# A change to a kernel

A Trainium2 kernel in Tile for eight cores. Each change is traced through the code before it is run; then its result is given, and at the end why.

## The inputs

From the reference program:

~~~python
D_MODEL = 1024
BATCH = 1
SEQ = 256
DEPTH = 2
GRID_W = 64
CTX_LEN = 256
NA_HEADS = 8
NA_HEAD_DIM = 64
NA_WIDTH = NA_HEADS * NA_HEAD_DIM
NA_KR_MAX = 8
NA_KC = 16
SC_WIDTH = D_MODEL - NA_WIDTH
SC_CONV_W = 3
IN_WIDTH = 3 * NA_WIDTH + 3 * SC_WIDTH
CONF_CONV_W = 31
N_EXPERTS = 16
N_GROUPS = 4
EXPERTS_PER_GROUP = N_EXPERTS // N_GROUPS
TOP_K = 2
EXPERT_FF = 512
N_EVEN = (DEPTH + 1) // 2
N_ODD = DEPTH // 2
EPS = 1e-6
kernel_name = "hybrid_natten_shortconv_conformer_grouped_moe_dit"
SPLITS = [NA_WIDTH, 2 * NA_WIDTH, 3 * NA_WIDTH, 3 * NA_WIDTH + SC_WIDTH, 3 * NA_WIDTH + 2 * SC_WIDTH]
_drawn_inputs = setup_float32
def setup_float32(seed: int = 0) -> dict:
    key = jax.random.key(0)
    ks = iter(jax.random.split(key, 32))
    nrm = lambda shape, s: jax.random.normal(next(ks), shape, jnp.float32) * s
    d = D_MODEL
    return {
        "x": nrm((BATCH, SEQ, d), 1.0),
        "c": nrm((BATCH, d), 1.0),
        "ctx": nrm((BATCH, CTX_LEN, d), 1.0),
        "c_ctx": nrm((d,), 1.0),
        "norm1_g": 1.0 + nrm((DEPTH, d), 0.02),
        "norm2_g": 1.0 + nrm((DEPTH, d), 0.02),
        "w_mod": nrm((DEPTH, d, 6 * d), 0.5 * d ** -0.5),
        "b_mod": nrm((DEPTH, 6 * d), 0.02),
        "na_w_in": nrm((N_EVEN, d, IN_WIDTH), d ** -0.5),
        "na_rpb": nrm((N_EVEN, NA_HEADS, 2 * NA_KR_MAX - 1, 2 * NA_KC - 1), 0.02),
        "sc_conv_w": nrm((N_EVEN, SC_CONV_W, SC_WIDTH), SC_CONV_W ** -0.5),
        "ab_w_out": nrm((N_EVEN, d, d), d ** -0.5),
        "cf_pw1_w": nrm((N_ODD, d, 2 * d), d ** -0.5),
        "cf_pw1_b": nrm((N_ODD, 2 * d), 0.02),
        "cf_dw_w": nrm((N_ODD, CONF_CONV_W, d), CONF_CONV_W ** -0.5),
        "cf_dw_b": nrm((N_ODD, d), 0.02),
        "cf_ln_g": 1.0 + nrm((N_ODD, d), 0.02),
        "cf_ln_b": nrm((N_ODD, d), 0.02),
        "cf_pw2_w": nrm((N_ODD, d, d), d ** -0.5),
        "cf_pw2_b": nrm((N_ODD, d), 0.02),
        "router_w": nrm((d, N_EXPERTS), d ** -0.5),
        "router_b": nrm((N_EXPERTS,), 0.01),
        "moe_w1": nrm((DEPTH, N_EXPERTS, d, EXPERT_FF), d ** -0.5),
        "moe_w3": nrm((DEPTH, N_EXPERTS, d, EXPERT_FF), d ** -0.5),
        "moe_w2": nrm((DEPTH, N_EXPERTS, EXPERT_FF, d), EXPERT_FF ** -0.5),
        "final_g": 1.0 + nrm((d,), 0.02),
    }
def setup_float32(seed=0):
    import zlib
    import numpy as np
    out = dict(_drawn_inputs(seed))
    spreads = {}
    factors = {'na_rpb': 64.0,
     'cf_pw1_b': 5.407,
     'cf_ln_g': 16.992,
     'cf_ln_b': 7.218,
     'cf_pw2_b': 13.894,
     'final_g': 8.093}
    for name, (base, spread) in spreads.items():
        noise = np.random.default_rng([zlib.crc32(name.encode()), seed]).standard_normal(out[name].shape)
        drawn = base * np.exp(spread * noise) if base else spread * noise
        out[name] = __import__('jax').numpy.asarray(drawn.astype(out[name].dtype))
    for name, factor in factors.items():
        out[name] = (out[name] * factor).astype(out[name].dtype)
    return out
def setup_inputs():
    return {k: jnp.asarray(v).astype(jnp.bfloat16) for k, v in setup_float32(0).items()}
~~~

## The kernel

This version passes the check below. Parts that the changes do not touch are left out, as marked.

~~~python
import numpy as np
import ml_dtypes
import concourse.bass as bass
from concourse import mybir
from concourse.expressions import smax, smin
BF = mybir.dt.bfloat16
F32 = mybir.dt.float32
I32 = mybir.dt.int32
ALU = mybir.AluOpType
AF = mybir.ActivationFunctionType
AX = mybir.AxisListType
RG = [list(range(8))]
EPS = 1e-6
D = 1024
CAP = 128
def input_shard_spec():
    a = ("core_a", "core_b", "hbm")
    return {
        "na_rpb": (None, a, None, None),
        "sc_conv_w": (None, None, a),
        "ab_w_out": (None, None, a),
        "cf_dw_w": (None, None, a),
        "cf_dw_b": (None, a),
        "cf_pw2_w": (None, None, a),
        "cf_pw2_b": (None, a),
    }
def host_consts():
    ident = np.eye(128, dtype=np.float32)
    flip = np.zeros((128, 128), np.float32)
    for r in range(2):
        for w in range(64):
            flip[r * 64 + 63 - w, r * 64 + w] = 1.0
    upper = np.triu(np.ones((128, 128), np.float32), 1)
    ones = np.ones((128, 128), np.float32)
    cols = np.arange(64)
# ... lines 36 to 38 left out
    v01 = np.tile(valid, (2, 4))
    vneg = (v01 - 1.0) * 30000.0
    upper = upper + 1024.0 * ident
    iota = np.tile(np.arange(128, dtype=np.float32), (128, 1))
    bf = np.concatenate([ident, flip, upper, ones, v01, vneg, iota], axis=1)
    return bf.astype(ml_dtypes.bfloat16)
def kernel(tc, ins, outs):
    nc = tc.nc
    V, S, G, T, SP = nc.vector, nc.scalar, nc.gpsimd, nc.tensor, nc.sync
    pid = nc.partition_id()
    cbf_d = nc.inline_tensor(host_consts(), name="kconst_bf")
    with tc.sbuf_pool(name="sb", bufs=1) as p, tc.psum_pool(name="pa", bufs=4) as pa, \
            tc.psum_pool(name="pb", bufs=2) as pb, tc.psum_pool(name="pss", bufs=2) as pss:
        def bank(pool, tag, dt=F32):
            return pool.tile([128, 512 if dt == F32 else 1024], dt, name=tag + ("f" if dt == F32 else "h"), tag=tag)
        def A4(dt=F32):
            return bank(pa, "a", dt)
        def B2(dt=F32):
            return bank(pb, "b", dt)
        def SM(dt=F32):
            return bank(pss, "s", dt)
        shared = {"abR": "R1", "pay4R": "R1", "pay8R0": "R1", "sq": "sq", "sq4": "sq", "sq5": "sq", "sq8": "sq",
                  "pay5R": "payR", "tg": "PT", "gcs": "rbc", "us": "sgm", "early_a": "w1_1", "early_b": "w3_1", "early_c": "w2_1"}
        def sb(shape, dt, name):
            base = name[2:] if name[:2] in ("M0", "M1", "O0", "O1") and name[2:] != "x1" else name
            return p.tile(shape, dt, name=name, tag=shared.get(base, base))
        def wait_for(dma, inst):
            tc.add_manual_dep(dma.ins, inst.ins.name, mybir.DependencyInfo(mybir.DependencyClass.Sync, mybir.DependencyReason.DATA), reason="load window")
# ... lines 67 to 84 left out
        SP.dma_start(out=xin[:, 0:2, :], in_=ins["x"][0].rearrange("(i p) d -> p i d", p=128))
        SP.dma_start(out=wmA, in_=ins["w_mod"][0].rearrange("(k p) n -> p k n", p=128)[:, :, bass.ds(pid * 256, 256)])
        SP.dma_start(out=xin[:, 2:4, :], in_=ins["ctx"][0].rearrange("(i p) d -> p i d", p=128))
        pr1 = sb([128, 128], BF, "pr1")
# ... lines 89 to 92 left out
        for rr in range(2):
            SP.dma_start(out=brow[rr * 64:rr * 64 + 64], in_=bass.AP(tensor=rp.tensor, offset=(5 - rr) * 31 - 48, ap=[[1, 64], [1, 219]]))
        pr3 = sb([64, 128], BF, "pr3")
        V.memset(pr3[:], 0.0)
# ... lines 97 to 101 left out
        small = [(pr3[60:63, 64:128], ins["sc_conv_w"][0]), (pr3[28:44, 0:64], dw[0:31:2, 0:64]), (pr3[28:43, 64:128], dw[1:31:2, 0:64]),
                 (pr3[44:59, 0:64], dw[1:31:2, 64:128]), (pr3[44:60, 64:128], dw[0:31:2, 64:128]),
                 (pr3[0:8, :], ins["cf_ln_g"].rearrange("a (k d) -> (a k) d", d=128)), (pr3[8:16, :], ins["cf_ln_b"].rearrange("a (k d) -> (a k) d", d=128)),
                 (pr3[16:24, :], ins["final_g"].rearrange("(k d) -> k d", d=128)), (pr3[24:25, :], ins["cf_pw1_b"][0:1, bass.ds(pid * 128, 128)]),
                 (pr3[25:26, :], ins["cf_pw1_b"][0:1, bass.ds(pid * 128 + 1024, 128)]), (pr3[26:27, :], ins["cf_dw_b"][0:1, :]), (pr3[27:28, :], ins["cf_pw2_b"][0:1, :])]
        small += [(rwo[:], ins["router_w"][bass.ds(pid * 128, 128), :]), (rbr[:], ins["router_b"].rearrange("(a e) -> a e", a=1))]
        for o, i_ in small[0:6]:
            G.dma_start(out=o, in_=i_)
# ... lines 110 to 117 left out
        def load_projections(gate):
            def load(o, i_):
                wait_for(SP.dma_start(out=o, in_=i_), gate)
            def projection(s):
                load(win[:, :, s, :], ins["na_w_in"][0].rearrange("(k p) n -> p k n", p=128)[:, :, bass.ds(s * 512 + pid * 64, 64)])
            projection(0)
            projection(1)
# ... lines 125 to 127 left out
            wmb = ins["w_mod"][0].rearrange("(k p) n -> p k n", p=128)
            big = [(wmB[:, h * 4:h * 4 + 4], wmb[:, h * 4:h * 4 + 4, bass.ds(pid * 512 + 2048, 512)]) for h in range(2)]
            big += [(wout[0:64], ins["ab_w_out"][0][0:512].rearrange("(k p) n -> p k n", p=64)), (wout[64:128], ins["ab_w_out"][0][512:1024].rearrange("(k p) n -> p k n", p=64))]
            for o, i_ in big:
# ... lines 132 to 134 left out
        def weight(nm, l):
            if (nm, l) not in moe_w:
                moe_w[nm, l] = sb([128, 2, 4, 1024] if nm == "w2" else [128, 2, 8, 512], BF, f"{nm}_{l}")
            return moe_w[nm, l]
        wmC = sb([128, 8, 768], BF, "wmC")
        pw1 = sb([128, 8, 256], BF, "pw1")
        pw2 = sb([128, 8, 128], BF, "pw2")
        def ex(name, l, e):
            t = ins[name][l]
            return t[bass.ds(pid + 8 * e, 1)].rearrange("a r n -> (a r) n").rearrange("(k p) n -> p k n", p=128)
        def up_chunk(l, e, hf, j, k0=0, k1=8):
            sn = ("w1", "w3")[j]
            nm = "moe_" + sn
            return lambda: SP.dma_start(out=weight(sn, l)[:, e, k0:k1, hf * 256:hf * 256 + 256], in_=ex(nm, l, e)[:, k0:k1, hf * 256:hf * 256 + 256])
        def dn_chunk(l, e, n):
            return lambda: SP.dma_start(out=weight("w2", l)[:, e, :, n * 512:n * 512 + 512], in_=ex("moe_w2", l, e)[:, :, n * 512:n * 512 + 512])
        def moe_chunks(l):
            return [up_chunk(l, e, hf, j) for e in range(2) for hf in range(2) for j in range(2)] + [dn_chunk(l, e, n) for e in range(2) for n in range(2)]
        wm1 = ins["w_mod"][1].rearrange("(k p) n -> p k n", p=128)
        pwv = ins["cf_pw1_w"][0].rearrange("(k p) n -> p k n", p=128)
        c_mod1 = lambda: SP.dma_start(out=wmC[:, :, 0:256], in_=wm1[:, :, bass.ds(pid * 256, 256)])
        c_mod2 = [(lambda h: lambda: SP.dma_start(out=wmC[:, h * 4:h * 4 + 4, 256:768], in_=wm1[:, h * 4:h * 4 + 4, bass.ds(pid * 512 + 2048, 512)]))(h) for h in range(2)]
        c_pw1 = [(lambda h: lambda: SP.dma_start(out=pw1[:, :, h * 128:h * 128 + 128], in_=pwv[:, :, bass.ds(pid * 128 + h * 1024, 128)]))(h) for h in (1, 0)]
        c_pw2 = lambda: SP.dma_start(out=pw2[:], in_=ins["cf_pw2_w"][0].rearrange("(k p) n -> p k n", p=128))
        m0, m1c = moe_chunks(0), moe_chunks(1)
        half = [up_chunk(1, 0, 1, 1, k0, k0 + 4) for k0 in (0, 4)]
        plan = [m0[0:1], m0[1:3], m0[3:12] + [c_mod1] + c_pw1, [], c_mod2 + [c_pw2] + m1c[0:2], m1c[2:3] + half[0:1], half[1:2] + m1c[4:5], m1c[5:], []]
        def window(i, inst):
            for f in plan[i]:
                d = f()
                if inst is not None:
                    wait_for(d, inst)
        ident = kb[:, 0:128]
        flip = kb[:, 128:256]
        upper = kb[:, 256:384]
        onesb = kb[:, 384:512]
        v01 = kb[:, 512:768]
        vneg = kb[:, 768:1024]
        iota = iota2 = kb[:, 1024:1152]
        kf = sb([128, 128], F32, "kf")
        V.tensor_copy(kf[:], ident)
        identf = kf[:]
        id2 = sb([128, 64], BF, "id2")
        V.tensor_tensor(id2[:], ident[:, 0:64], ident[:, 64:128], op=ALU.add)
        epst = sb([128, 1], F32, "epst")
        V.memset(epst[:], EPS)
        def exchange(pairs, pattern, mode, stream=None):
            with tc.collective(replica_groups=RG, shared_outs=[d for d, _ in pairs], sems=len(pairs), stream=stream) as cc:
                incs = [cc.remote_dma_broadcast_einops(d, s_, remote_sem=sem, **{mode: pattern}) for (d, s_), sem in zip(pairs, cc.sems)]
                for (d, _), sem, inc in zip(pairs, cc.sems, incs):
                    cc.wait_inc(sem, inc, acquire=[d])
        def allgather(*pairs, stream=None):
            exchange(pairs, "R p f -> S p R f", "repeat", stream)
        def alltoall(*pairs):
            exchange(pairs, "R p S f -> S p R f", "rearrange")
        gates, hooks = {}, {}
        def follow(inst, prev):
            tc.add_manual_dep(inst.ins, prev.ins.name, mybir.DependencyInfo(mybir.DependencyClass.NoSync, mybir.DependencyReason.SCHED_ONLY), reason="issue order")
            return inst
        def table(name, after):
            follow(S.preload_act_table_set(name), after)
        LNEXP, SILU = "natural_log_exp_and_others", "silu_and_others"
        def rstd_of(ss, n, name, scale=1.0 / D):
            ln = sb([128, n], F32, name + "_ln")
            S.activation(ln[:], ss, AF.Ln, bias=epst[:], scale=scale)
            rs = sb([128, n], F32, name + "_rs")
            hooks["exp"] = S.activation(rs[:], ln[:], AF.Exp, scale=-0.5)
            return rs
        def warm(n, prev, dst, cols=512):
            for _ in range(n):
                m = T.matmul(dst[:, 0:cols], zer[:, 0:128], zer[:, 0:cols], start=True, stop=True)
                if prev is not None:
                    follow(m, prev)
            return m
        wt = A4()
        warm(7, None, wt)
        ctp = SM(BF)
        ctt = T.transpose(ctp[:, 0:16], ct[:], ident[0:16, 0:16])
        cte = sb([128, 16], F32, "cte")
        hooks["cte"] = S.activation(cte[:], ctp[:, 0:16], AF.Exp, scale=-1.0)
        V.tensor_scalar(cte[:], cte[:], 1e30, 1.0, op0=ALU.min, op1=ALU.add)
        V.reciprocal(cte[:], cte[:])
        sT = sb([128, 8, 2], BF, "sT")
        hooks["sT"] = V.tensor_tensor(sT[:].rearrange("p k v -> p v k"), ctp[:, 0:16].rearrange("p (v k) -> p v k", v=2), cte[:].rearrange("p (v k) -> p v k", v=2), op=ALU.mult)
        def modmm(w, nb, v, name, c0=0, stream=None, prev=None, prevc=None):
            ps = SM()
            for b in range(nb):
                for k in range(8):
                    mm = T.matmul(ps[:, b * v:b * v + v], w[:, k, c0 + b * 128:c0 + b * 128 + 128], sT[:, k, 0:v], start=(k == 0), stop=(k == 7))
                    if prev is not None:
                        follow(mm, prev)
            hooks["gemv"] = mm
            loc = sb([128, nb * v], F32, name + "_l")
            gates[name] = V.tensor_copy(loc[:], ps[:, 0:nb * v])
            if prevc is not None:
                follow(gates[name], prevc)
            al = sb([128, 8, nb * v], F32, name + "_a")
# ... lines 232 to 239 left out
        qkx, qkc = B2(), B2()
        prp = SM(BF)
        lprp = follow(T.transpose(prp[:, 0:128], pr1[:], ident), warm(3, hooks["gemv"], qkx))
        prm = sb([128, 128], F32, "prm")
        prmc = S.copy(prm[:], prp[:, 0:128])
        def g1n(l):
            return prm[:, l * 8:l * 8 + 8]
        def g2n(l):
            return prm[:, 16 + l * 8:24 + l * 8]
        def bm(l, c):
            return prm[:, 32 + l * 48 + c * 8:40 + l * 48 + c * 8]
        ssx = sb([128, 4], F32, "ssx")
        def square(i, prev):
            if i % 2 == 0:
                q = S.activation(xn[:, i, :], xin[:, i, :], AF.Square, accum_out=ssx[:, i:i + 1])
            else:
                q = V.scalar_tensor_tensor(xn[:, i, :], xin[:, i, :], 1.0, xin[:, i, :], op0=ALU.mult, op1=ALU.mult, accum_out=ssx[:, i:i + 1])
            return follow(q, prev)
        def normx(i, prev):
            return follow(V.tensor_scalar(xn[:, i, :], xin[:, i, :], rsx[i // 2][:, i % 2:i % 2 + 1], None, op0=ALU.mult), prev)
# ... lines 260 to 270 left out
        sh1 = sb([128, 8, 2], F32, "sh1")
        hooks["A1"] = V.tensor_tensor(A1[:], mA[:, 8:16, :], bm(0, 1).unsqueeze(2).to_broadcast([128, 8, 2]), op=ALU.add)
        V.tensor_tensor(sh1[:], mA[:, 0:8, :], bm(0, 0).unsqueeze(2).to_broadcast([128, 8, 2]), op=ALU.add)
        lastA = V.scalar_tensor_tensor(A1[:], A1[:], 1.0, g1n(0).unsqueeze(2).to_broadcast([128, 8, 2]), op0=ALU.add, op1=ALU.mult)
        follow(hooks["A1"], q3)
        lastn = normx(3, normx(2, lastA))
        ordered = lprp
        def pe(inst):
            nonlocal ordered
            if ordered is not None:
                follow(inst, ordered)
            ordered = inst
            return inst
# ... lines 284 to 293 left out
        for v in range(2):
            for kk in range(2):
                ps = pst[v * 2 + kk]
                for k4 in range(4):
                    k = kk * 4 + k4
                    if kk == 1:
                        S.activation(hT[:, k, v * 256:v * 256 + 256], ps[:, k4 * 256:k4 * 256 + 256], AF.Identity, bias=sh1[:, k, v:v + 1], scale=A1[:, k, v:v + 1])
                    else:
                        lastv = follow(V.tensor_scalar(hT[:, k, v * 256:v * 256 + 256], ps[:, k4 * 256:k4 * 256 + 256], A1[:, k, v:v + 1], sh1[:, k, v:v + 1], op0=ALU.mult, op1=ALU.add), lastn)
        follow(V.tensor_copy(xo[:], xin[:, 0:2, bass.ds(pid * 128, 128)]), lastv)
        for k in range(8):
            pe(T.matmul(qkx[:, 0:256], win[:, k, 0:2, :].rearrange("p s c -> p (s c)"), hT[:, k, 0:256], start=(k == 0), stop=(k == 7)))
# ... lines 306 to 314 left out
        for t in range(2):
            w0 = brow[:, 62 - 62 * t:63 - 62 * t]
            braw = bass.AP(tensor=w0.tensor, offset=w0.offset, ap=[w0.ap[0], [31, 4], [1, 64]])
            G.tensor_tensor(bmask[:, t].rearrange("p (a b) -> p a b", a=4), braw, v01.rearrange("p (a b) -> p a b", a=4), op=ALU.mult)
            G.tensor_tensor(bmask[:, t], bmask[:, t], vneg, op=ALU.add)
        scs, nms = [A4(), A4()], []
        for t in range(2):
            pe(T.matmul(scs[t][:, 0:256], flip, bmask[:, t, :], start=True, stop=False))
            pe(T.matmul(scs[t][:, 0:256], qT[:, t * 128:t * 128 + 128], kT[:, 0:256], start=False, stop=True))
        for t in range(2):
            pe(T.matmul(scs[t][:, 256:512], qT[:, t * 128:t * 128 + 128], kT[:, 256:512], start=True, stop=True))
        for t in range(2):
            nm = sb([128, 1], F32, f"nm{t}")
            nms.append(nm)
            lastmax = V.tensor_reduce(nm[:], scs[t][:], axis=AX.X, op=ALU.max, negate=True)
        gh = A4()
        for k in range(8):
            pe(T.matmul(gh[:, 0:256], win[:, k, 4:6, :].rearrange("p s c -> p (s c)"), hT[:, k, 0:256], start=(k == 0), stop=(k == 7)))
        pr3p = SM(BF)
        lpe = pe(T.transpose(pr3p[:, 0:64], pr3[:], ident[0:64, 0:64]))
        pm3 = sb([128, 64], F32, "pm3")
# ... lines 336 to 341 left out
        for t in range(2):
            rsum = sb([128, 1], F32, f"rsum{t}")
            rsums.append(rsum)
            lexp = follow(S.activation(prob[:, t], scs[t][:], AF.Exp, bias=nms[t][:], accum_out=rsum[:]), lexp if t else vtc)
        gbp = A4()
        for k in range(8):
# ... lines 348 to 353 left out
        PT = sb([128, 4, 256], BF, "PT")
        def normalise(t):
            V.reciprocal(rsums[t][:], rsums[t][:])
            V.tensor_scalar(prob[:, t], prob[:, t], rsums[t][:], None, op0=ALU.mult)
            pt = A4(BF)
            for kt in range(4):
                pe(T.transpose(pt[:, kt * 128:kt * 128 + 128], prob[:, t, kt * 128:kt * 128 + 128], ident))
            return pt
        pts = [normalise(0)]
        vps = SM(BF)
        for i in range(2):
            pe(T.transpose(vps[:, i * 128:i * 128 + 128], vT[:, i * 128:i * 128 + 128], ident))
        vv = sb([128, 2, 2, 64], BF, "vv")
        vvc = follow(S.copy(vv[:].rearrange("p a b c -> p (a b c)"), vps[:, 0:256]), gcp)
        V.tensor_tensor(us[64:128, 1:257], gh[64:128, 0:256], gcs[64:128, :], op=ALU.mult)
        cap3 = SM()
        for j in range(3):
            T.matmul(cap3[64:128, 0:256], dsc[64:128, j, :], us[64:128, j:j + 256], start=(j == 0), stop=(j == 2))
# ... lines 372 to 377 left out
        for t in range(2):
            aps = SM()
            for kt in range(4):
                lpv = pe(T.matmul(aps[0:64, 0:128], vv[:, kt % 2, kt // 2, :], PT[:, kt, t * 128:t * 128 + 128], start=(kt == 0), stop=(kt == 3)))
# ... lines 382 to 386 left out
        xres = sb([128, 256], F32, "xres")
        xop = SM(BF)
        for i in range(2):
            T.transpose(xop[:, i * 128:i * 128 + 128], xo[:, i, :], ident)
        V.tensor_copy(xres[:], xop[:, 0:256])
        def biased(m, l, c, name):
            t = sb([128, 8], F32, name)
            V.tensor_tensor(t[:], m, bm(l, c), op=ALU.add)
            return t
        def own(t, name, prev=None):
            o = sb([128, 1], F32, name)
            c = V.tensor_copy(o[:], t[:, bass.ds(pid, 1)])
            if prev is not None:
                follow(c, prev)
            return o
        def scaled(m, l, c, g, name):
            t = biased(m, l, c, name)
            V.scalar_tensor_tensor(t[:], t[:], 1.0, g, op0=ALU.add, op1=ALU.mult)
            return t
        rwf = sb([128, 16], F32, "rwf")
        follow(V.tensor_copy(rwf[:], rwo[:]), p2)
        rbp = SM()
        T.matmul(rbp[:, 0:16], onesb[0:1, :], rbr[:], start=True, stop=True)
        rb = sb([128, 16], F32, "rb")
        V.tensor_copy(rb[:], rbp[:, 0:16])
        rbx = sb([128, 4, 4, 4], F32, "rbx")
        for g in range(4):
            V.tensor_tensor(rbx[:, g], rb[:, g * 4:g * 4 + 4].unsqueeze(1).to_broadcast([128, 4, 4]), dgm[:].rearrange("p (a b) -> p a b", a=4), op=ALU.add)
            V.tensor_tensor(rbx[:, g], rbx[:, g], rb[:, g * 4:g * 4 + 4].unsqueeze(2).to_broadcast([128, 4, 4]), op=ALU.add)
        def layer_consts(l, m, prev=None):
            n = f"L{l}"
            d = dict()
            def seq(inst):
                if d.get("last") is not None:
                    follow(inst, d["last"])
                d["last"] = inst
            d["last"] = prev
            def bias(c, nm):
                t = sb([128, 8], F32, nm)
                seq(V.tensor_tensor(t[:], m[:, (c - 2) * 8:(c - 2) * 8 + 8], bm(l, c), op=ALU.add))
                return t
            def pick(t, nm):
                o = sb([128, 1], F32, nm)
                seq(V.tensor_copy(o[:], t[:, bass.ds(pid, 1)]))
                return o
            g1, A2 = bias(2, n + "g1"), bias(4, n + "A2")
# ... lines 433 to 442 left out
            def token_bias(prev_pe, prev_v):
                cp = SM()
                for k in range(8):
                    mm = T.matmul(cp[:, 0:16], shh[:, k:k + 1].to_broadcast([128, 128]), rw[:, k, :], start=(k == 0), stop=(k == 7))
                    if prev_pe is not None:
                        follow(mm, prev_pe)
                ctok = sb([128, 16], F32, n + "ctok")
                c = V.tensor_copy(ctok[:], cp[:, 0:16])
                if prev_v is not None:
                    follow(c, prev_v)
                d["ctok"], d["gate"] = ctok, c
# ... lines 454 to 456 left out
        def diagonals(a, b, prev):
            for j in range(a, b):
                follow(V.tensor_scalar(dj[:, j, :], id2[:], pm3[:, 28 + j:29 + j], None, op0=ALU.mult), prev)
        def out_stage(l, yps, res, d, win_i):
# ... lines 461 to 464 left out
            for t in range(2):
# ... lines 466 to 468 left out
                V.tensor_scalar(xa[:, c], x1[:, c], d["A2o"][:], None, op0=ALU.mult)
            lp = SM()
            for i in range(2):
                T.matmul(lp[:, i * 17:i * 17 + 16], x1[:, i * 128:i * 128 + 128], d["arw"][:], start=True, stop=True)
                T.matmul(lp[:, i * 17 + 16:i * 17 + 17], sq[:, i * 128:i * 128 + 128], onesb[:, 0:1], start=True, stop=True)
            st = sb([128, 34], F32, n + "st")
            stc = V.tensor_copy(st[:], lp[:, 0:34])
            tp = SM(BF)
            for i in range(2):
                ltr = T.transpose(tp[:, i * 128:i * 128 + 128], xa[:, i * 128:i * 128 + 128], ident)
            d["token_bias"](ltr, stc)
            d["ltr"] = ltr
            pay = sb([128, 256], BF, n + "pay")
            rdy = d["rdy"] = S.copy(pay[:], tp[:, 0:256])
            stR = sb([128, 8, 34], F32, n + "stR")
            payR = sb([128, 8, 256], BF, n + "payR")
            allgather((stR[:], st[:]), (payR[:], pay[:]))
            window(win_i, d["gate"])
            return x1, payR, stR
        def moe(l, payR, stR, d, res, win_i, mid=None, late=None):
            n = f"M{l}"
            first = A4()
            if late is not None:
                late(d["ltr"], True)
            warm(16 if l == 0 else 15, d["ltr"], first)
            red = sb([128, 2, 17], F32, n + "red")
            stv = stR[:].rearrange("p r (i f) -> p i f r", i=2)
            first_red = V.reduce_sum(red[:, :, 16], stv[:, :, 16], axis=AX.X)
            rs = rstd_of(red[:, :, 16], 2, n + "rs")
            follow(V.reduce_sum(red[:, :, 0:16], stv[:, :, 0:16], axis=AX.X), first_red)
            lg = sb([128, 2, 16], F32, n + "lg")
            for i in range(2):
                V.scalar_tensor_tensor(lg[:, i], red[:, i, 0:16], rs[:, i:i + 1], d["ctok"][:], op0=ALU.mult, op1=ALU.add)
            sc = sb([128, 2, 16], F32, n + "sc")
            table(SILU, S.activation(sc[:], lg[:], AF.Exp, scale=-1.0))
            V.tensor_scalar(sc[:], sc[:], 1e30, 1.0, op0=ALU.min, op1=ALU.add)
            V.reciprocal(sc[:], sc[:])
            P = sb([128, 2, 4, 4, 4], F32, n + "P")
            scv = sc[:].rearrange("p i (g e) -> p (i g) e", g=4)
            Pv = P[:].rearrange("p i g a b -> p (i g) a b")
            V.tensor_tensor(Pv, scv.unsqueeze(2).to_broadcast([128, 8, 4, 4]), scv.unsqueeze(3).to_broadcast([128, 8, 4, 4]), op=ALU.add)
            Pf = P[:].rearrange("p i g a b -> p i (g a b)")
            V.tensor_tensor(Pf, Pf, rbx[:].rearrange("p g a b -> p (g a b)").unsqueeze(1).to_broadcast([128, 2, 64]), op=ALU.add)
            rm = sb([128, 2, 16], F32, n + "rm")
            V.reduce_max(rm[:].rearrange("p i e -> p (i e)"), P[:].rearrange("p i g a b -> p (i g a) b"), axis=AX.X)
            gm = sb([128, 2], F32, n + "gm")
            V.reduce_max(gm[:], rm[:], axis=AX.X)
            mko = sb([128, 2, 2], BF, n + "mko")
            cmp = V.tensor_tensor(mko[:].unsqueeze(3), rm[:].rearrange("p i (h r) -> p i h r", h=2)[:, :, :, bass.ds(pid, 1)],
                                  gm[:].unsqueeze(2).unsqueeze(3).to_broadcast([128, 2, 2, 1]), op=ALU.is_ge)
            mask = sb([128, 2, 16], BF, n + "mask")
            follow(V.tensor_tensor(mask[:], rm[:], gm[:].unsqueeze(2).to_broadcast([128, 2, 16]), op=ALU.is_ge), cmp)
            pp = SM()
            T.matmul(pp[:, 0:2], upper, mko[:, 0, :], start=True, stop=True)
            T.matmul(pp[:, 2:4], upper, mko[:, 1, :], start=True, stop=False)
            T.matmul(pp[:, 2:4], onesb, mko[:, 0, :], start=False, stop=True)
            T.matmul(pp[:, 4:6], onesb, mko[:, 0, :], start=True, stop=False)
            lpp = T.matmul(pp[:, 4:6], onesb, mko[:, 1, :], start=False, stop=True)
            cp = SM()
            for i in range(2):
                lcp = follow(T.matmul(cp[:, 0:16], onesb, mask[:, i], start=(i == 0), stop=(i == 1)), lpp)
            warm(3, lcp, first)
            ci = sb([1, 2], I32, n + "ci")
            top = sb([1, 1], I32, n + "top")
            pos = sb([128, 2, 2], F32, n + "pos")
            lpos = V.tensor_scalar(pos[:].rearrange("p i e -> p (i e)"), pp[:, 0:4], -1024.0, None, op0=ALU.add)
            sg = sb([128, 2, 2, 128], BF, n + "sg")
            ltop = follow(V.reduce_max(top[:], cp[0:1, 0:16], axis=AX.X), lpos)
            def select(e, prev):
                for i in range(2):
                    c = V.tensor_scalar(sg[:, i, e], iota, pos[:, i, e:e + 1], rs[:, i:i + 1], op0=ALU.is_equal, op1=ALU.mult)
                    prev = follow(c, prev) if prev is not None else c
                return prev
            follow(V.tensor_scalar(ci[:], pp[0:1, 4:6], 16.0, 128.0, op0=ALU.max, op1=ALU.min), select(0, ltop))
            hg = sb([128, 2, 8, 128], BF, n + "hg")
            act = sb([128, 2, 4, 128], BF, n + "act")
            yc = sb([128, 2, 1024], BF, n + "yc")
            gs = sb([128, 2, 2, 128], BF, n + "gs")
            gT = sb([128, 2, 256], BF, n + "gT")
            a2i = [sb([128, 8, 128], BF, n + f"a2i{t}") for t in range(2)]
            a2o = [sb([128, 8, 128], BF, n + f"a2o{t}") for t in range(2)]
            def gates(prev=None):
                ws = sb([128, 2, 16], F32, n + "ws")
                w = V.tensor_tensor(ws[:], mask[:], sc[:], op=ALU.mult)
                if prev is not None:
                    follow(w, prev)
                wsum = sb([128, 2], F32, n + "wsum")
                V.reduce_sum(wsum[:], ws[:], axis=AX.X)
                V.reciprocal(wsum[:], wsum[:])
                gt = sb([128, 2, 2], F32, n + "gt")
                V.tensor_tensor(gt[:].unsqueeze(3), ws[:].rearrange("p i (h r) -> p i h r", h=2)[:, :, :, bass.ds(pid, 1)],
                                wsum[:].unsqueeze(2).unsqueeze(3).to_broadcast([128, 2, 2, 1]), op=ALU.mult)
                return gt
            def second_pass():
                gt = gates()
                pos2 = sb([128, 2, 2], F32, n + "pos2")
                V.tensor_scalar(pos2[:], pos[:], -float(CAP), None, op0=ALU.add)
                tp2 = B2(BF)
                banks = [A4() for _ in range(3)]
                turn = iter(range(100))
                def A():
                    return banks[next(turn) % 3]
                for i in range(2):
                    for e in range(2):
                        V.tensor_scalar(sg[:, i, e], iota2, pos2[:, i, e:e + 1], rs[:, i:i + 1], op0=ALU.is_equal, op1=ALU.mult)
                        V.tensor_scalar(gs[:, i, e], iota2, pos2[:, i, e:e + 1], gt[:, i, e:e + 1], op0=ALU.is_equal, op1=ALU.mult)
                        T.transpose(tp2[:, e * 256 + i * 128:e * 256 + i * 128 + 128], gs[:, i, e], ident)
                V.tensor_copy(gT[:].rearrange("p e t -> p (e t)"), tp2[:, 0:512])
                for kk in range(4):
                    pg = A()
                    for k2 in range(2):
                        for i in range(2):
                            T.matmul(pg[:, k2 * 256:k2 * 256 + 256], payR[:, kk * 2 + k2, i * 128:i * 128 + 128], sg[:, i].rearrange("p e s -> p (e s)"), start=(i == 0), stop=(i == 1))
                    for k2 in range(2):
                        k = kk * 2 + k2
                        V.tensor_scalar(hg[:, :, k], pg[:, k2 * 256:k2 * 256 + 256].rearrange("p (e s) -> p e s", e=2), d["sh2"][:, k:k + 1], None, op0=ALU.add)
                for e in range(2):
                    p1, p3 = A(), A()
                    for k in range(8):
                        T.matmul(p1[:], hg[:, e, k], weight("w1", l)[:, e, k], start=(k == 0), stop=(k == 7))
                    for k in range(8):
                        T.matmul(p3[:], hg[:, e, k], weight("w3", l)[:, e, k], start=(k == 0), stop=(k == 7))
                    for hf in range(2):
                        c = slice(hf * 256, hf * 256 + 256)
                        si = sb([128, 256], F32, n + f"si{hf}")
                        S.activation(si[:], p1[:, c], AF.Silu)
                        V.tensor_tensor(yc[:, e, c], si[:], p3[:, c], op=ALU.mult)
                    pt = tp2
                    for f in range(4):
                        T.transpose(pt[:, f * 128:f * 128 + 128], yc[:, e, f * 128:f * 128 + 128], ident)
                    V.tensor_copy(act[:, e].rearrange("p f s -> p (f s)"), pt[:, 0:512])
                    for nn in range(2):
                        pd = A()
                        for f in range(4):
                            T.matmul(pd[:], act[:, e, f], weight("w2", l)[:, e, f, nn * 512:nn * 512 + 512], start=(f == 0), stop=(f == 3))
                        V.tensor_copy(yc[:, e, nn * 512:nn * 512 + 512], pd[:])
                for kk in range(4):
                    pd = A()
                    for k2 in range(2):
                        k = kk * 2 + k2
                        for e in range(2):
                            T.matmul(pd[:, k2 * 256:k2 * 256 + 256], yc[:, e, k * 128:k * 128 + 128], gT[:, e], start=(e == 0), stop=(e == 1))
                    for t in range(2):
                        V.tensor_copy(a2i[t][:, kk * 2:kk * 2 + 2], pd[:].rearrange("p (k t c) -> p k t c", k=2, t=2)[:, :, t])
                alltoall((hg[:, 0], a2i[0][:]), (hg[:, 1], a2i[1][:]))
                part = A()
                for r in range(8):
                    T.matmul(part[:, 0:256], ident, hg[:, :, r], start=(r == 0), stop=(r == 7))
                lres = V.scalar_tensor_tensor(res[:], part[:, 0:256], d["g2o"][:], res[:], op0=ALU.mult, op1=ALU.add)
                if late is not None:
                    late(None, False)
                select(0, lres)
                V.tensor_copy(ci[:], ci[:])
            most = nc.values_load(top[0:1, 0:1], min_val=0, max_val=256)
            with tc.If(most > CAP, preferred_fallthrough_block=False):
                second_pass()
            lsel = select(1, None)
            shape = [T.shape_register(2 * l + e) for e in range(2)]
            def gather(e):
                parts = [(0, 2, V), (2, 4, S), (4, 6, V), (6, 8, V)] if e == 0 else [(0, 4, V), (4, 8, S)]
                for k0, k1, eng in parts:
                    ps = first if e + k0 == 0 else A4()
                    for k in range(k0, k1):
                        for i in range(2):
                            c = (k - k0) * 128
                            lastg = T.matmul(ps[:, c:c + 128], payR[:, k, i * 128:i * 128 + 128], sg[:, i, e], start=(i == 0), stop=(i == 1))
                    if eng is V:
                        nk = k1 - k0
                        hooks["hg"] = V.tensor_tensor(hg[:, e, k0:k1], ps[:, 0:nk * 128].rearrange("p (a b) -> p a b", a=nk), d["sh2"][:, k0:k1].unsqueeze(2).to_broadcast([128, nk, 128]), op=ALU.add)
                    else:
                        for k in range(k0, k1):
                            S.activation(hg[:, e, k], ps[:, (k - k0) * 128:(k - k0) * 128 + 128], AF.Identity, bias=d["sh2"][:, k:k + 1])
                return lastg
            def up(e, hf):
                ps = A4()
                for f in range(2):
                    for (w, o) in ((weight("w1", l), 0), (weight("w3", l), 256)):
                        for k in range(8):
                            fo = (hf * 2 + f) * 128
                            o_, m_ = ps[:, o + f * 128:o + f * 128 + 128], hg[:, e, k]
                            if k > 0:
                                o_, m_ = o_.shape_from_register(shape[e]), m_.shape_from_register(shape[e])
                            mm = T.matmul(o_, w[:, e, k, fo:fo + 128], m_, start=(k == 0), stop=(k == 7))
                            follow(mm, ms)
                si = sb([128, 256], F32, n + f"si{hf}")
                last = S.activation(si[:], ps[:, 0:256], AF.Silu)
                prod = V.tensor_tensor(act[:, e, hf * 2:hf * 2 + 2].rearrange("p a b -> p (a b)"), si[:], ps[:, 256:512], op=ALU.mult)
                hooks["prod"] = prod
                return last
            lastg = gather(0)
            hg0 = hooks["hg"]
            if l == 0:
                diagonals(0, 12, hooks["hg"])
            cnt = nc.values_load_multi_w_load_instructions(ci[0:1, 0:2], engines=[mybir.EngineType.PE], min_val=16, max_val=128)[1]
            ms = T.move_shape(shape, [[(1, c)] for c in cnt])
            follow(ms, lastg)
# ... lines 665 to 675 left out
            for i in range(2):
                for e in range(2):
                    g_ = V.tensor_scalar(gs[:, i, e], iota, pos[:, i, e:e + 1], gt[:, i, e:e + 1], op0=ALU.is_equal, op1=ALU.mult)
                    follow(g_, hg1)
                    T.transpose(gtp[:, e * 256 + i * 128:e * 256 + i * 128 + 128], gs[:, i, e], ident)
            V.tensor_copy(gT[:].rearrange("p e t -> p (e t)"), gtp[:, 0:512])
            for e in range(2):
                for c0, c1, eng in ((0, 512, S), (512, 1024, V)) if e == 0 else ((0, 512, S), (512, 768, V), (768, 1024, S)):
                    ps = A4()
                    for f in range(4):
                        lastd = T.matmul(ps[:, 0:c1 - c0], act[:, e, f], weight("w2", l)[:, e, f, c0:c1], start=(f == 0), stop=(f == 3))
                    if eng is S:
                        S.copy(yc[:, e, c0:c1], ps[:, 0:c1 - c0])
                    else:
                        ycv = V.tensor_copy(yc[:, e, c0:c1], ps[:, 0:c1 - c0])
                        if l == 0 and e == 0:
                            diagonals(20, 32, ycv)
                if e == 1 and mid is not None:
                    mid(lastd)
            lsc = lastd
            for t in range(2):
                for kk in range(4):
# ... lines 698 to 704 left out
                    if kk % 2 == 0:
                        S.copy(o, ps[:, 0:256])
                    else:
                        rdy = V.tensor_copy(o, ps[:, 0:256])
            alltoall((a2o[0][:], a2i[0][:]), (a2o[1][:], a2i[1][:]))
            window(win_i, rdy)
            sums = [B2(), B2()]
            if late is None:
                warm(3, lsc, sums[0])
            for t in range(2):
                for r in range(8):
                    lhs, rhs = (ident, a2o[t][:, r, :]) if late is None else (a2o[t][:, r, :], ident)
                    T.matmul(sums[t][:, 0:128], lhs, rhs, start=(r == 0), stop=(r == 7))
            return [sums[t][:, 0:128] for t in range(2)]
        def chan_sum(dst, src):
            for i in range(2):
                m = T.matmul(dst[:, i:i + 1], src[:, i * 128:i * 128 + 128], onesb[:, 0:1], start=True, stop=True)
            return m
        lay0 = layer_consts(0, modB[:].rearrange("p r b -> p (r b)"), p2)
# ... lines 724 to 729 left out
        def early_mod(prev):
            m = modmm(wmC, 2, 1, "modC1", stream="mod", prev=prev)
            m = m[:].rearrange("p r b -> p (r b)")
            c1["sh1b"] = biased(m[:, 0:8], 1, 0, "sh1b")
            c1["A1b"] = scaled(m[:, 8:16], 1, 1, g1n(1), "A1b")
            c1["A1bo"] = own(c1["A1b"], "A1bo")
# ... lines 736 to 744 left out
        st4R = sb([128, 8, 2], F32, "st4R")
        lp = SM()
        for t in range(2):
            c = slice(t * 128, t * 128 + 128)
            V.scalar_tensor_tensor(x2[:, c], m0s[t], lay0["g2o"][:], x1[:, c], op0=ALU.mult, op1=ALU.add)
            V.tensor_scalar(pay4[:, t], x2[:, c], A1bo[:], None, op0=ALU.mult)
            S.activation(sq[:, c], x2[:, c], AF.Square)
            lcs = T.matmul(lp[:, t:t + 1], sq[:, c], onesb[:, 0:1], start=True, stop=True)
        st4 = sb([128, 2], F32, "st4")
        rdy4 = V.tensor_copy(st4[:], lp[:, 0:2])
# ... lines 755 to 757 left out
        V.tensor_copy(sh1h[:], sh1b[:])
        cap = SM()
        for h in range(2):
            for k in range(8):
# ... lines 762 to 764 left out
        ss4 = sb([128, 2], F32, "ss4")
        V.reduce_sum(ss4[:], st4R[:].rearrange("p r f -> p f r"), axis=AX.X)
        rs4 = rstd_of(ss4[:], 2, "rs4")
        pag = [B2() for _ in range(2)]
        def bcast(v, dst, prev=None):
            for i in range(2):
                m = T.matmul(dst[:, i * 128:i * 128 + 128], v[:, i:i + 1].to_broadcast([128, 128]), identf, start=True, stop=True)
                if prev is not None:
                    follow(m, prev)
            return m
        def pw1mm(t, h):
            for k in range(8):
                last = pe(T.matmul(pag[h][:, t * 128:t * 128 + 128], pw1[:, k, h * 128:h * 128 + 128], pay4R[:, t, k], start=(k == 0), stop=(k == 7)))
            return last
# ... lines 779 to 781 left out
        pw1mm(1, 1)
        bp = SM()
        ordered = follow(bcast(rs4, bp, ordered), ordered)
        lastp = pw1mm(1, 0)
# ... lines 786 to 861 left out
        def late(prev, both):
            xp = SM()
            for i in range(2):
                m = T.matmul(xp[:, i * 128:i * 128 + 128], x3[:, i * 128:i * 128 + 128], identf, start=True, stop=True)
                if both:
                    follow(m, prev)
            c = S.copy(x3T[:], xp[:, 0:256])
            if both:
                follow(c, lay1["rdy"])
# ... lines 871 to 894 left out
~~~

## The check

Each version is built for the chip and then run in the instruction-level simulator with its race detector on. The run must end, and the outputs must be finite and agree with the reference within bounds. A version can fail by a data race, a semaphore race, a deadlock, NaN or inf, wrong values, a read of memory that it has not written, or a refusal by the build. The simulator fills memory that was never written with NaN and refuses most reads of bytes that still belong to an earlier tile. Tile gives a tile its slot at its first write; tiles of one tag take their slots in the order in which the code first writes them, while other ready work may be reordered; a deadlock over slots is found when the kernel is built.

## Change 1, to the kernel above

~~~diff
--- before.py
+++ after.py
@@ -176,6 +176,8 @@
         identf = kf[:]
         id2 = sb([128, 64], BF, "id2")
         V.tensor_tensor(id2[:], ident[:, 0:64], ident[:, 64:128], op=ALU.add)
+        shift = sb([1, 4], BF, "shift")
+        V.memset(shift[:], -1024.0)
         epst = sb([128, 1], F32, "epst")
         V.memset(epst[:], EPS)
         def exchange(pairs, pattern, mode, stream=None):
@@ -513,33 +515,29 @@
             V.reduce_max(rm[:].rearrange("p i e -> p (i e)"), P[:].rearrange("p i g a b -> p (i g a) b"), axis=AX.X)
             gm = sb([128, 2], F32, n + "gm")
             V.reduce_max(gm[:], rm[:], axis=AX.X)
+            mask = sb([128, 2, 16], BF, n + "mask")
+            cmp = V.tensor_tensor(mask[:], rm[:], gm[:].unsqueeze(2).to_broadcast([128, 2, 16]), op=ALU.is_ge)
             mko = sb([128, 2, 2], BF, n + "mko")
-            cmp = V.tensor_tensor(mko[:].unsqueeze(3), rm[:].rearrange("p i (h r) -> p i h r", h=2)[:, :, :, bass.ds(pid, 1)],
-                                  gm[:].unsqueeze(2).unsqueeze(3).to_broadcast([128, 2, 2, 1]), op=ALU.is_ge)
-            mask = sb([128, 2, 16], BF, n + "mask")
-            follow(V.tensor_tensor(mask[:], rm[:], gm[:].unsqueeze(2).to_broadcast([128, 2, 16]), op=ALU.is_ge), cmp)
-            pp = SM()
-            T.matmul(pp[:, 0:2], upper, mko[:, 0, :], start=True, stop=True)
-            T.matmul(pp[:, 2:4], upper, mko[:, 1, :], start=True, stop=False)
-            T.matmul(pp[:, 2:4], onesb, mko[:, 0, :], start=False, stop=True)
-            T.matmul(pp[:, 4:6], onesb, mko[:, 0, :], start=True, stop=False)
-            lpp = T.matmul(pp[:, 4:6], onesb, mko[:, 1, :], start=False, stop=True)
-            cp = SM()
+            follow(V.tensor_tensor(mko[:].unsqueeze(3), rm[:].rearrange("p i (h r) -> p i h r", h=2)[:, :, :, bass.ds(pid, 1)],
+                                   gm[:].unsqueeze(2).unsqueeze(3).to_broadcast([128, 2, 2, 1]), op=ALU.is_ge), cmp)
+            cp, pp = SM(), SM()
+            lcp = T.matmul(pp[:, 0:4], onesb[0:1, :], shift[:], start=True, stop=False)
             for i in range(2):
-                lcp = follow(T.matmul(cp[:, 0:16], onesb, mask[:, i], start=(i == 0), stop=(i == 1)), lpp)
+                lcp = follow(T.matmul(cp[:, 0:16], onesb, mask[:, i], start=(i == 0), stop=(i == 1)), lcp)
+            for c0, blocks in ((0, ((upper, 0),)), (2, ((onesb, 0), (upper, 1))), (4, ((onesb, 0), (onesb, 1)))):
+                for j, (w, i) in enumerate(blocks):
+                    lcp = follow(T.matmul(pp[:, c0:c0 + 2], w, mko[:, i, :], start=(c0 == 4 and j == 0), stop=(j == len(blocks) - 1)), lcp)
             warm(3, lcp, first)
             ci = sb([1, 2], I32, n + "ci")
             top = sb([1, 1], I32, n + "top")
-            pos = sb([128, 2, 2], F32, n + "pos")
-            lpos = V.tensor_scalar(pos[:].rearrange("p i e -> p (i e)"), pp[:, 0:4], -1024.0, None, op0=ALU.add)
             sg = sb([128, 2, 2, 128], BF, n + "sg")
-            ltop = follow(V.reduce_max(top[:], cp[0:1, 0:16], axis=AX.X), lpos)
+            ltop = V.reduce_max(top[:], cp[0:1, 0:16], axis=AX.X)
             def select(e, prev):
                 for i in range(2):
-                    c = V.tensor_scalar(sg[:, i, e], iota, pos[:, i, e:e + 1], rs[:, i:i + 1], op0=ALU.is_equal, op1=ALU.mult)
+                    c = V.tensor_scalar(sg[:, i, e], iota, pp[:, 2 * i + e:2 * i + e + 1], rs[:, i:i + 1], op0=ALU.is_equal, op1=ALU.mult)
                     prev = follow(c, prev) if prev is not None else c
                 return prev
-            follow(V.tensor_scalar(ci[:], pp[0:1, 4:6], 16.0, 128.0, op0=ALU.max, op1=ALU.min), select(0, ltop))
+            select(0, ltop)
             hg = sb([128, 2, 8, 128], BF, n + "hg")
             act = sb([128, 2, 4, 128], BF, n + "act")
             yc = sb([128, 2, 1024], BF, n + "yc")
@@ -562,7 +560,7 @@
             def second_pass():
                 gt = gates()
                 pos2 = sb([128, 2, 2], F32, n + "pos2")
-                V.tensor_scalar(pos2[:], pos[:], -float(CAP), None, op0=ALU.add)
+                V.tensor_scalar(pos2[:].rearrange("p i e -> p (i e)"), pp[:, 0:4], -float(CAP), None, op0=ALU.add)
                 tp2 = B2(BF)
                 banks = [A4() for _ in range(3)]
                 turn = iter(range(100))
@@ -618,11 +616,12 @@
                 if late is not None:
                     late(None, False)
                 select(0, lres)
-                V.tensor_copy(ci[:], ci[:])
             most = nc.values_load(top[0:1, 0:1], min_val=0, max_val=256)
             with tc.If(most > CAP, preferred_fallthrough_block=False):
                 second_pass()
-            lsel = select(1, None)
+            lci = V.tensor_scalar(ci[:], pp[0:1, 4:6], 16.0, 128.0, op0=ALU.max, op1=ALU.min)
+            pos = sb([128, 2, 2], F32, n + "pos")
+            follow(V.tensor_copy(pos[:].rearrange("p i e -> p (i e)"), pp[:, 0:4]), select(1, lci))
             shape = [T.shape_register(2 * l + e) for e in range(2)]
             def gather(e):
                 parts = [(0, 2, V), (2, 4, S), (4, 6, V), (6, 8, V)] if e == 0 else [(0, 4, V), (4, 8, S)]
~~~

### Trace

1. The diff, hunk by hunk.
   - Constants: a new SBUF tile `shift` [1, 4] bf16 under its own tag, set to -1024 by VectorE.
   - Routing: `mask` is now computed before `mko`. `cp, pp = SM(), SM()` are both declared up front. A K=1 matmul seeds `pp[:, 0:4]`. The `cp` matmuls go ahead of the rank matmuls, which are now `start=False` on columns 0:4.
   - The early `pos` and early `ci` writes go. `ltop` loses its `follow`. `select` reads its position scalar from `pp` in PSUM.
   - `second_pass`: `pos2` reads `pp`, and the self-copy of `ci` goes.
   - After the `If`: `ci` is written from `pp`, `pos` is created and copied from `pp`, and the name `lsel` goes.

2. `shift`: who writes it, and is the value exact? `V.memset(shift[:], -1024.0)` fills all four elements before any matmul reads them. The value -1024 is a power of two, exact in bf16. The name begins with "sh", so `sb` strips nothing and `shared` does not redirect it. Its growth is a few bytes per partition before padding, so no space sum is called for.

3. Operands of the seed: `T.matmul(pp[:, 0:4], onesb[0:1, :], shift[:], start=True, stop=False)`. The stationary operand is [1, 128] and the moving one [1, 4]. Both have K=1 and start at partition 0, and the output is [128, 4] fp32. Each output element is 1 × -1024. The matmul into `rbp` has the same legal form, `onesb[0:1, :]` against a one-row operand.

4. Does any matmul clear the bits that the seed needs? By the Trainium skill's PSUM page, a starting matmul clears the written-bits of its whole 2 KiB bank over the quadrants it writes, but leaves data alone. A non-starting one adds where a bit is set. Run the stream:
   - The seed clears the bank, writes columns 0..3 and sets their bits.
   - `cp`, i=0, has `start=True`, but `cp` is a separate tile in another bank, so the `pp` bits survive. For i=1 it accumulates.
   - c0=0, j=0: `start=(c0 == 4 and j == 0)` is False, so `upper`·mko0 adds to columns 0:2; stop is True.
   - c0=2, j=0: by the written-bits alone, `onesb`·mko0 adds to columns 2:4. At j=1 `upper`·mko1 adds by the same bits, with stop True.
   - c0=4, j=0: start is True, the bank's bits clear and columns 4:6 are overwritten. At j=1 it adds onto 4:6.
   The clear at c0=4 comes after the last add to 0:4, whose data stays. The `follow` chain through `lcp` holds this issue order, and matmuls complete in program order.

5. Are the values the old `pos`? `upper` is the strict upper triangle plus 1024 on the diagonal. A chosen token of block 0 with five chosen before it gets -1024 + 1024 + 5 = 5. An unchosen token with five before it gets -1019, which equals no `iota` entry in 0..127. A token in block 1 also gets the total of block 0. These are small fp32 integers, so the different addition order changes nothing. The pair of columns for block i is 2i and 2i+1, and `pp[:, 2 * i + e:...]` indexes i=0,e=0 → 0; i=0,e=1 → 1; i=1,e=0 → 2; i=1,e=1 → 3. The old flattening "p i e -> p (i e)" gives the same.

6. Is a position scalar in PSUM legal? In `select` the tensor input is `iota` (SBUF, bf16). The two [128, 1] scalars are `pp[...]` and `rs`, both fp32, so they satisfy the shared-dtype rule. VectorE may read PSUM, and the Trainium skill's PSUM page does not count pointer scalars towards its limit of one PSUM tensor input. All start at partition 0, so the quadrant hazard does not arise.

7. Can VectorE read `pp` while TensorE writes columns 4:6 of the same bank? `select(0, ltop)` is written after all the `pp` matmuls, and Tile serialises two engines on one bank of one tensor. The wait therefore covers the last 4:6 matmul as well. `warm(3, lcp, first)` writes `first`, another bank. The `cp` read by `ltop` is a different bank from `pp`, so removing the `lpos` order removes no needed wait: `ltop` needs only `cp`, and the `pos` it followed no longer exists there.

8. Slots of tag "s", two in number: does the longer life of `pp` lock them? First-write order is `pp` (seed), then `cp`, although declared in reverse. The seed has no routing input and may issue early, but it still comes after earlier "s" tiles. Their readers (`st`, `ctok`, `pay`, and `x3T` in layer 1) do not depend on `pp`. `pp` then holds one slot and `cp` the other until `ltop`.

9. Within layer 1's `second_pass`, `late(None, False)` writes `xp = SM()` while `pp` is still needed afterwards. Could `xp` wait for `pp`? Slots come from a free pool. The slot of `cp` is free, since its only reader `ltop` produces `top`, which `most` loads before the `If`. `xp` takes that slot and is drained by `S.copy(x3T[:], ...)`. In layer 0 `late` is not taken in the printed signature's default, and `second_pass` otherwise uses tags "a" and "b". So `pp` can live across the block without a cycle.

10. After the `If`, `pp` is read by `lci`, `select(1, lci)` and the `pos` copy, all on VectorE and chained. Their prerequisites are `pp`, `rs` and free destinations, none of which needs a later "s" tile. The slot is released before `mid(lastd)` needs one.

11. `ci`: the removed self-copy inside the block also removes a write, so is any load left early? `values_load_multi_w_load_instructions(ci[0:1, 0:2], ...)` comes after `lci = V.tensor_scalar(ci[:], pp[0:1, 4:6], 16.0, 128.0, ...)`, the same formula as before, now on both paths. Every byte of [1, 2] is written before the read, and the range 16..128 holds.

12. `pos`: is there any reader before its first write? `second_pass` now derives `pos2` from `pp[:, 0:4]`. The printed `gs` loop reads `pos[:, i, e:e + 1]` after the copy. No earlier printed reader remains.

13. `sg` on both paths: with the block not taken, e=0 keeps the first selection. With it taken, e=0 is rebuilt by `select(0, lres)` from the untouched `pp`, and e=1 is written afterwards by `select(1, lci)`. The order of `mask` and `mko` is free, since each reads only `rm` and `gm`.

14. The removed name `lsel` has no printed reader, and lines 665 to 675 are left out. No guess is made there; `lpp` and `lpos` likewise have no printed reader left.

15. Weighing: the riskiest new access is the use of `pp` across the conditional block, with the accumulated seed beneath it. `start=(c0 == 4 and j == 0)` delays the second clear until columns 0:4 are final, and the slot of `cp` is free for `xp`. No printed line leads to a fault. The forecast is a pass, with residual doubt over slot choice and the unprinted lines.

Verdict before the run: it passes the check (chance of passing: 82 in 100).

### Result

The version deadlocked.

~~~text
concourse.bass_interp.DeadlockException: Deadlock detected!
Core 0, ins I-851, InstTensorCopy from kernel.py::624 deadlocked waiting for instruction I-853, InstTensorScalarPtr from kernel.py::537 to start in instruction I-851
Core 0, ins I-852, InstTensorScalarPtr from kernel.py::537 deadlocked waiting for instruction I-851, InstTensorCopy from kernel.py::624 to start in instruction I-852
Core 0, ins I-853, InstTensorScalarPtr from kernel.py::537 deadlocked waiting for instruction I-851, InstTensorCopy from kernel.py::624 to start in instruction I-853
Core 0, ins I-853, InstTensorScalarPtr from kernel.py::537 deadlocked waiting for instruction I-852, InstTensorScalarPtr from kernel.py::537 to start in instruction I-853
Core 0, ins I-949, InstMatmult from kernel.py::633 deadlocked waiting for instruction I-852, InstTensorScalarPtr from kernel.py::537 to complete in instruction I-949
Core 0, ins I-950, InstMatmult from kernel.py::633 deadlocked waiting for instruction I-853, InstTensorScalarPtr from kernel.py::537 to complete in instruction I-950
Core 0, ins I-950, InstMatmult from kernel.py::633 deadlocked waiting for instruction I-949, InstMatmult from kernel.py::633 to start in instruction I-950
Core 0, ins I-951, InstMatmult from kernel.py::633 deadlocked waiting for instruction I-950, InstMatmult from kernel.py::633 to start in instruction I-951
Core 0, ins I-952, InstMatmult from kernel.py::633 deadlocked waiting for
~~~

## Why change 1 failed

Another version passed the same check. Against the failing version:

~~~diff
--- before.py
+++ after.py
@@ -176,7 +176,7 @@
         identf = kf[:]
         id2 = sb([128, 64], BF, "id2")
         V.tensor_tensor(id2[:], ident[:, 0:64], ident[:, 64:128], op=ALU.add)
-        shift = sb([1, 4], BF, "shift")
+        shift = sb([1, 2], BF, "shift")
         V.memset(shift[:], -1024.0)
         epst = sb([128, 1], F32, "epst")
         V.memset(epst[:], EPS)
@@ -521,10 +521,13 @@
             follow(V.tensor_tensor(mko[:].unsqueeze(3), rm[:].rearrange("p i (h r) -> p i h r", h=2)[:, :, :, bass.ds(pid, 1)],
                                    gm[:].unsqueeze(2).unsqueeze(3).to_broadcast([128, 2, 2, 1]), op=ALU.is_ge), cmp)
             cp, pp = SM(), SM()
-            lcp = T.matmul(pp[:, 0:4], onesb[0:1, :], shift[:], start=True, stop=False)
+            lcp = None
             for i in range(2):
-                lcp = follow(T.matmul(cp[:, 0:16], onesb, mask[:, i], start=(i == 0), stop=(i == 1)), lcp)
+                m = T.matmul(cp[:, 0:16], onesb, mask[:, i], start=(i == 0), stop=(i == 1))
+                lcp = follow(m, lcp) if lcp is not None else m
             for c0, blocks in ((0, ((upper, 0),)), (2, ((onesb, 0), (upper, 1))), (4, ((onesb, 0), (onesb, 1)))):
+                if c0 < 4:
+                    lcp = follow(T.matmul(pp[:, c0:c0 + 2], onesb[0:1, :], shift[:], start=True, stop=False), lcp)
                 for j, (w, i) in enumerate(blocks):
                     lcp = follow(T.matmul(pp[:, c0:c0 + 2], w, mko[:, i, :], start=(c0 == 4 and j == 0), stop=(j == len(blocks) - 1)), lcp)
             warm(3, lcp, first)
@@ -621,7 +624,8 @@
                 second_pass()
             lci = V.tensor_scalar(ci[:], pp[0:1, 4:6], 16.0, 128.0, op0=ALU.max, op1=ALU.min)
             pos = sb([128, 2, 2], F32, n + "pos")
-            follow(V.tensor_copy(pos[:].rearrange("p i e -> p (i e)"), pp[:, 0:4]), select(1, lci))
+            lci = select(1, lci)
+            follow(V.tensor_copy(pos[:].rearrange("p i e -> p (i e)"), pp[:, 0:4]), lci)
             shape = [T.shape_register(2 * l + e) for e in range(2)]
             def gather(e):
                 parts = [(0, 2, V), (2, 4, S), (4, 6, V), (6, 8, V)] if e == 0 else [(0, 4, V), (4, 8, S)]
~~~

The line is `follow(V.tensor_copy(pos[:].rearrange("p i e -> p (i e)"), pp[:, 0:4]), select(1, lci))`. Python evaluates arguments from left to right, so the copy is traced first, as I-851. `select(1, lci)` then traces its two tensor_scalar instructions, I-852 and I-853, and returns the second. `follow` therefore makes I-851 wait for I-853, which was traced after it.

The message also has I-852 and I-853 waiting for I-851 to start, and I-853 for I-852. That closes the cycle I-851 → I-853 → I-851. The matmuls I-949 to I-951 only wait behind it.

The message does not state where the edges back to I-851 come from. The memory all three share is `pp`: the copy reads `pp[:, 0:4]`, and `select` now reads `pp[:, 2 * i + e:2 * i + e + 1]`. Likely Tile keeps traced order among accesses to that PSUM tile on one engine.

The passing kernel had the same argument order in `follow(V.tensor_scalar(ci[:], pp[0:1, 4:6], ...), select(0, ltop))`. There `select` read `pos` in SBUF and shared no tile with that write, so no edge ran back.

The repair traces `lci = select(1, lci)` first and only then the copy with `follow(..., lci)`. All edges among these three now point to earlier instructions, which cures the cycle. The repair also splits the seed into two matmuls and writes `cp` first; those lines neither add nor remove an edge among the three. The deciding rule, that no wait may form a cycle, comes from the message.

On a chip. The build stops while the instructions are being ordered, so no program exists and nothing reaches a chip.

The trace in hindsight. Step 10 went wrong. It says `lci`, `select(1, lci)` and the `pos` copy are "all on VectorE and chained" and checks only slots. It took the chain to run in the order `follow` asks for and never expanded the nested call: the copy is created before `select` runs. The printed `def follow(inst, prev)` and `select`, which creates its instructions when called, show an edge from the earlier instruction to a later one. Comparing what `select` reads before and after the change shows the new shared tile `pp`.

Step 13 concerns another order, `select(0, lres)` inside the block before `select(1, lci)` after it, and the message does not contradict it. Step 15's "No printed line leads to a fault" is false, since the diff prints the `pos` copy with its nested `select`. Step 8 and step 9 spent the deadlock question on tag "s" slots, which the message does not mention.

Step 9's remark that layer 0 does not take `late` rests on a call that is not printed. Step 10's claim that the slot of `pp` is free before `mid(lastd)` is likewise not tested here. Step 4's seed arithmetic is not contradicted by the result.

To carry over. When a change nests an instruction and the call that creates its predecessors inside one `follow`, write out the order in which Python creates them. If the instruction comes first, check whether the change makes it share a tile with those later ones, since an ordering edge back closes a cycle.
